# A change to a kernel

A Trainium2 kernel in raw Bass for eight cores. Each change is traced through the code before it is run; then its result is given, and at the end why.

## The inputs

From the reference program:

~~~python
D_MODEL = 1024
BATCH = 32
SEQ = 256
DEPTH = 4
DEC_BATCH = 2
DEC_SEQ = 1024
GRID_W = 64
N_MIXERS = 2
EXPAND = 2
D_INNER = EXPAND * D_MODEL
CONV_K = 31
RET_HEADS = 4
RET_DK = D_MODEL // RET_HEADS
RET_DV = D_INNER // RET_HEADS
CHUNK = 128
ROPE_BASE = 10000.0
EPS = 1e-6
N_CONV = (DEPTH + 1) // 2
N_RET = DEPTH // 2
def setup_inputs(seed: int = 0) -> dict:
    key = jax.random.key(seed)
    ks = jax.random.split(key, 24)
    f32 = jnp.float32
    nrm = lambda k, shape, s: jax.random.normal(k, shape, f32) * s
    base_decay = np.log(-np.log(1.0 - 2.0 ** (-5.0 - np.arange(RET_HEADS)))).astype(np.float32)
    return {
        "x_prompt": nrm(ks[0], (BATCH, SEQ, D_MODEL), 1.0),
        "x_sample": nrm(ks[1], (DEC_BATCH, DEC_SEQ, D_MODEL), 1.0),
        "c": nrm(ks[2], (DEC_BATCH, D_MODEL), 1.0),
        "state_ret": nrm(ks[3], (DEC_BATCH, N_RET, 2, RET_HEADS, RET_DK, RET_DV), 0.5),
        "c_ctx": nrm(ks[4], (D_MODEL,), 1.0),
        "ada_w": nrm(ks[5], (DEPTH, D_MODEL, 3 * D_MODEL), D_MODEL ** -0.5),
        "ada_b": nrm(ks[6], (DEPTH, 3 * D_MODEL), 0.01),
        "norm_g": 1.0 + nrm(ks[7], (DEPTH, D_MODEL), 0.01),
        "final_norm_g": 1.0 + nrm(ks[8], (D_MODEL,), 0.01),
        "conv_w_in": nrm(ks[9], (N_CONV, D_MODEL, 3 * D_INNER), D_MODEL ** -0.5),
        "conv_dw": nrm(ks[10], (N_CONV, CONV_K, D_INNER), CONV_K ** -0.5),
        "conv_dw_b": nrm(ks[11], (N_CONV, D_INNER), 0.01),
        "conv_ln_g": 1.0 + nrm(ks[12], (N_CONV, D_INNER), 0.01),
        "conv_ln_b": nrm(ks[13], (N_CONV, D_INNER), 0.01),
        "conv_w_out": nrm(ks[14], (N_CONV, D_INNER, D_MODEL), D_INNER ** -0.5),
        "ret_w_in": nrm(ks[15], (N_RET, D_MODEL, 2 * D_MODEL + 2 * D_INNER), D_MODEL ** -0.5),
        "ret_log_decay": jnp.asarray(base_decay)[None, None, :] + nrm(ks[16], (N_RET, 2, RET_HEADS), 0.1),
        "ret_gn_g": 1.0 + nrm(ks[17], (N_RET, D_INNER), 0.01),
        "ret_w_out": nrm(ks[18], (N_RET, D_INNER, D_MODEL), D_INNER ** -0.5),
    }
~~~

## The kernel

This version passes the check below. Parts that the changes do not touch are left out, as marked.

~~~python
import numpy as np
from contextlib import ExitStack
import concourse.bass as bass
import concourse.mybir as mybir
from concourse.bass_utils import run_bass_kernel_spmd
F32 = mybir.dt.float32
BF16 = mybir.dt.bfloat16
AF = mybir.ActivationFunctionType
ALU = mybir.AluOpType
D = 1024
DI = 2048
T = 1280
SEG = 256
NSEG = 5
KW = 31
NPH = 4
# ... lines 17 to 19 left out
SEGM = 64
H = 4
NL = 4
EPS = 1e-6
BLKS = [(0, 512), (512, 512), (1024, 256)]
BI = range(3)
UPW = NSEG * SEGW
YW = NSEG * SEGM
# ... lines 28 to 35 left out
    def mark(self, key):
        self.n += self.step
        self.table[key] = self.n
        return self.sem, self.step
# ... lines 40 to 45 left out
    def wait_ge(self, count, key):
        v = count.at(key)
        if v > self.passed.get(count.name, 0):
            self.passed[count.name] = v
            self.e.wait_ge(count.sem, v)
class Banks:
    def __init__(self):
        self.where = {}
# ... lines 54 to 59 left out
        return self.put(key, min(ring, key=lambda b: (self.age.get(b, 0), b)))
# ... lines 61 to 63 left out
        before = self.holder.get(bank)
        self.holder[bank] = key
        self.where[key] = bank
        return bank, before
class Draft:
    def wait_ge(self, sem, v):
        return self
    def then_inc(self, sem, v):
        return self
    def matmul(self, *a, **k):
        return self
# ... lines 75 to 144 left out
def build_program():
# ... lines 146 to 150 left out
    prm_d = din("prm", [128, NPRM])
# ... lines 152 to 154 left out
    cdw_d = din("cdw", [2, 128, 64 * NTAP * NPH])
# ... lines 156 to 163 left out
    with ExitStack() as es:
        def sb(name, shape, dt):
            return es.enter_context(nc.sbuf_tensor(name, shape, dt))
        XT = sb("XT", [128, 8, T], F32)
        HT = sb("HT", [128, 8, T], BF16)
        PRM = sb("PRM", [128, NPRM], F32)
        CONDT = sb("CONDT", [128, 16], F32)
        SCT = sb("SCT", [128, 8, 2], BF16)
# ... lines 172 to 178 stand in the diff
        WB = [sb(f"WB{i}", [128, 4096], BF16) for i in range(2)]
        ADA = [sb(f"ADA{i}", [128, 8, 128], BF16) for i in range(2)]
        RSB = sb("RSB", [128, 512], F32)
        TF = [sb(f"TF{i}", [128, 512], F32) for i in range(4)]
        TB = [sb(f"TB{i}", [128, 512], BF16) for i in range(4)]
        FST = [sb(f"FST{i}", [128, 2, 512], F32) for i in range(2)]
        SMALL = sb("SMALL", [128, 64], F32)
        LG = sb("LG", [128, 24], F32)
        EPSC = sb("EPSC", [128, 1], F32)
        COLS = sb("COLS", [128, 4, 8], F32)
        ARF = sb("ARF", [128, 3584], F32)
        AR = sb("AR", [128, 38016], BF16)
        ps = [es.enter_context(nc.psum_tensor(f"ps{i}", [128, 512], F32)) for i in range(8)]
        psb = [ps[i][:].bitcast(BF16) for i in range(8)]
        PSTAT = 5
        PSTATS = (5, 4, 5)
        CONV = (0, 1, 2, 3, 4, 6, 7)
        TAIL = (0, 1, 2, 3, 6, 7)
        STEPS = [(ft, bi) for bi in BI for ft in range(8)]
        ALL = tuple(range(8))
# ... lines 199 to 213 left out
        TAPS = ARF[:, 0:64 * NTAP * NPH]
# ... lines 215 to 217 left out
        V = [AR[:, i * 5120:(i + 1) * 5120].rearrange("p (t v) -> p t v", t=10) for i in range(2)]
        R1 = AR[:, 10240:15360].rearrange("p (r t) -> p r t", r=4)
        KS = AR[:, 15360:20480].rearrange("p (t w k) -> p t w k", t=10, w=2)
        ST = [AR[:, 20480 + i * 4096:24576 + i * 4096].rearrange("p (r d v) -> p r d v", r=4, d=2) for i in range(2)]
        QS = AR[:, 28672:32768].rearrange("p (r w d t) -> p r w d t", r=4, w=2, d=2)
        SG = AR[:, 32768:37888].rearrange("p (t v) -> p t v", t=10)
        PT = [x.rearrange("p (j i) -> p j i", j=2) for x in (TB[0][:], TB[1][:], TB[2][:], TB[3][:], RSB[:].bitcast(BF16)[:, 0:512])]
        COS = ARF[:, 0:1024]
        SIN = ARF[:, 1024:2048]
        DT = ARF[:, 2048:2560]
        WQ = ARF[:].bitcast(BF16)[:, 5120:5632].rearrange("p (w i) -> p w i", w=2)
        E1 = ARF[:, 2816:2944]
        E2 = ARF[:, 2944:3072]
        DIJ = ARF[:, 3072:3200]
        FS = [FST[0], FST[1]]
# ... lines 233 to 238 stand in the diff
            o, ww = POFF[name]
            return PRM[:, o + a:o + a + (ww - a if w is None else w)]
        isS = prm("isS")
        def x_done(l, kt, bi):
            return ("free", ("o", l, kt, bi) if l % 2 == 0 else ("o", l, H - 1, kt, bi))
        def rsb(l, bi):
            t0, n = BLKS[bi]
# ... lines 246 to 250 left out
        def conv_out(ct, bi):
            a, w = 128 * bi, BLKS[bi][1] // 4
            return C[:, ct, :, a:a + w]
        def by_phase(tile, bi):
            return tile[:, :BLKS[bi][1]].rearrange("p (f t) -> p f t", f=NPH)
        def chunks_of(rows):
            return rows.rearrange("p t (f m) -> p f t m", f=NPH)
        pe_done = Count(nc, "pe_done")
        act_done = Count(nc, "act_done")
        dve_done = Count(nc, "dve_done")
        pool_done = Count(nc, "pool_done")
# ... lines 262 to 275 left out
        c_in = [Count(nc, f"c_in{k}", 16) for k in range(2)]
        rope_in = Count(nc, "rope_in", 16)
        ext_in = [Count(nc, f"ext_in{k}", 16) for k in range(2)]
        st_out = [[Count(nc, f"st_out{d}{k}", 16) for k in range(2)] for d in range(2)]
        y_out = [Count(nc, f"y_out{k}", 16) for k in range(4)]
        counts = [pe_done, act_done, dve_done, pool_done, prm_in, cond_in, *wo_in, wo3_in, *wx_in, *wg_in, *cwo_in, rope_in, taps_in, *u4_in, *c_in,
                  *x_in, *ada0_in, *wa_in, *wb_in, *ada_in, *ext_in, *st_out[0], *st_out[1], *y_out]
        banks = Banks()
        def ada_slot(l, ot):
            return ot % 4
# ... lines 286 to 295 stand in the diff
            return wx_in[ct - 2] if l == 0 and ct in (2, 3) else wa_in[ct % 2]
        def mods_after(pr, k):
            return 0 if pr == 0 and k < 3 else 2 if k == 3 and 1 <= pr <= 5 else 1
        GATES = [(ct, bi) for ct in range(12) for bi in BI] + [(ct, bi) for bi in BI for ct in range(12, 16)]
        def gate_weights(ct):
            return WA[ct // 2 % 2][:, ct % 2]
        def todo_of(l):
            return [(l, ot) for ot in range(16, 24) if l % 2 == 0] + [(l + 1, ot) for ot in range(24 if l % 2 == 0 else 16) if l < 3]
        def tensor_program(e):
            q = Stream(e)
            todo = []
            def claim(key, at=None, ring=None):
                bank, before = banks.take_of(key, ring) if at is None else banks.put(key, at)
                for c in (act_done, dve_done):
                    if ("free", before) in c.table:
                        q.wait_ge(c, ("free", before))
                return ps[bank]
            def mod_group(l, ot):
                pm = claim(("mod", l, ot), ring=ALL if l == 2 and ot < 16 else CONV if l or ot >= 16 else TAIL)
# ... lines 315 to 325 left out
            def mod_drain(k):
                for _ in range(min(k, len(todo))):
                    mod_group(*todo.pop(0))
            def rms_sum(l, kt, bi):
                n = BLKS[bi][1]
                pst = claim(("ms", l, bi), at=PSTATS[bi]) if kt == 0 else ps[PSTATS[bi]]
                q.wait_ge(pool_done, "ones")
                q.wait_ge(act_done, ("sq", l, bi, kt))
                e.matmul(pst[:, :n], lhsT=ONESD[:], rhs=TB[kt % 4][:, :n], start=(kt == 0), stop=(kt == 7)).then_inc(*pe_done.mark(("sqmm", l, bi, kt)))
# ... lines 335 to 337 left out
            def conv_ab(l, ct, bi):
                t0, n = BLKS[bi]
                for w_, name in ((0, "a"), (1, "b")):
                    pa = claim((name, l, ct, bi), ring=CONV)
                    q.wait_ge(ab_in(l, ct), ("ab", l, ct))
                    q.wait_ge(act_done, ("ht", l, bi, 7))
# ... lines 344 to 358 left out
            def tail(l, out, last_zt=None):
                for i, (ft, bi) in enumerate(STEPS):
                    out(ft, bi)
                    if i >= 3:
                        rms_sum(l + 1, *STEPS[i - 3])
                    if i == 4 and last_zt is not None:
                        last_zt()
                for kt, bi in STEPS[-3:]:
                    rms_sum(l + 1, kt, bi)
            def conv_layer(l):
# ... lines 369 to 372 left out
                for pr in range(8):
                    if pr + 1 < 8:
                        for k in range(2):
                            for bi in BI:
                                conv_ab(l, 2 * pr + 2 + k, bi)
                            mod_drain(mods_after(pr, k))
# ... lines 379 to 403 stand in the diff
                q.wait_ge(cwo_in[ft], l)
                q.wait_ge(dve_done, ("z", l, 12, bi))
                for c in range(15):
                    if c > 12:
                        q.wait_ge(dve_done, ("z", l, c, bi))
                    e.matmul(by_phase(po, bi), lhsT=wv[:, c, :], rhs=conv_out(c, bi), start=(c == 0), stop=False)
                q.wait_ge(dve_done, ("z", l, 15, bi))
                e.matmul(by_phase(po, bi), lhsT=wv[:, 15, :], rhs=conv_out(15, bi), start=False, stop=True).then_inc(*pe_done.mark(("o", l, ft, bi)))
            def ret_qk(l, h, which, bi):
                t0, n = BLKS[bi]
                for x in range(2):
                    pq = claim(("qk", l, h, which, bi, x), ring=ALL if h else CONV)
                    q.wait_ge(act_done, ("ht", l, bi, 7))
# ... lines 417 to 421 left out
            def ret_vg(l, h, which, t):
                pv = claim(("vg", l, h, which, t), ring=ALL if (h, which) != (0, 0) else CONV)
                q.wait_ge(act_done, ("ht", l, t // 4, 7))
# ... lines 425 to 428 left out
                e.matmul(pv[:], lhsT=HT[:, 7, t * 128:(t + 1) * 128], rhs=wv[:, 7, :], start=False, stop=True).then_inc(*pe_done.mark(("vg", l, h, which, t)))
# ... lines 430 to 453 left out
            def ret_kv(l, h, d, r):
                for dkt in range(2):
                    pp = claim(("kv", l, h, d, r, dkt), ring=ALL)
                    q.wait_ge(act_done, ("ks", l, h, r))
                    q.wait_ge(act_done, ("free", ("vg", l, h, 0, 2 * r + 1)))
                    e.matmul(pp[:], lhsT=KS[:, 2 * r, d, dkt * 128:(dkt + 1) * 128], rhs=V[h % 2][:, 2 * r, :], start=True, stop=False)
                    e.matmul(pp[:], lhsT=KS[:, 2 * r + 1, d, dkt * 128:(dkt + 1) * 128], rhs=V[h % 2][:, 2 * r + 1, :], start=False, stop=True).then_inc(*pe_done.mark(("kv", l, h, d, r, dkt)))
            def ret_o(l, h, r):
                for c in range(2):
# ... lines 463 to 466 left out
                    last = e.matmul(po[:], lhsT=PT[r][:, 1, c * 128:(c + 1) * 128], rhs=V[h % 2][:, 2 * r, :], start=False, stop=(r == 4))
                    if r < 4:
                        q.wait_ge(dve_done, ("qs", l, h, r))
                        for d in range(2):
                            q.wait_ge(act_done, ("st", l, h, d, r))
                            for dkt in range(2):
                                last = e.matmul(po[:], lhsT=QS[:, r, d, dkt, c * 128:(c + 1) * 128], rhs=ST[d][:, r, dkt, :], start=False, stop=(d == 1 and dkt == 1))
                    last.then_inc(*pe_done.mark(("ro", l, h, t)))
# ... lines 475 to 483 left out
            def ret_out(l, h, ft, bi):
# ... lines 485 to 488 left out
                if h < 3:
                    q.wait_ge(wo_in[ft // 2 % 2], (l, h, ft // 2))
# ... lines 491 to 497 left out
            def ret_layer(l):
# ... lines 499 to 503 left out
                for h in range(H):
                    ret_kt(l, h, 0)
                    ret_kt(l, h, 3)
                    for s in range(NSEG):
# ... lines 508 to 520 left out
                        if h == H - 1:
                            mod_drain(2)
                    for r in range(NSEG):
# ... lines 524 to 535 left out
                        if h == H - 1:
                            mod_drain(1)
                mod_drain(1)
# ... lines 539 to 551 left out
        def scalar_program(e):
            q = Stream(e)
            def rms_square(l, kt, bi):
# ... lines 555 to 567 left out
                e.activation(out=TB[kt % 4][:, :n], in_=XT[:, kt, t0:t0 + n], func=AF.Square).then_inc(*act_done.mark(("sq", l, bi, kt)))
            def rms_rs(l, bi):
                n = BLKS[bi][1]
                q.wait_ge(pe_done, ("sqmm", l, bi, 7))
                q.wait_ge(pool_done, "ones")
# ... lines 573 to 575 left out
                e.activation(out=rs, in_=ps[PSTATS[bi]][:, :n], func=AF.Ln, bias=EPSC[:], scale=1.0).then_inc(*act_done.mark(("free", ("ms", l, bi))))
                q.wait_ge(act_done, ("free", ("ms", l, bi)))
                e.activation(out=rs, in_=rs, func=AF.Exp, scale=-0.5).then_inc(*act_done.mark(("rs", l, bi)))
            def rms_ht(l, kt, bi):
# ... lines 580 to 582 left out
                if l % 2 == 0:
                    to, of = HT[:, kt, t0:t0 + n], TF[kt % 4][:, :n]
                else:
                    to = chunks_of(HT[:, kt, t0:t0 + n].rearrange("p (t i) -> p t i", i=128))
                    of = TF[kt % 4][:, :n].rearrange("p (f t m) -> p f t m", t=n // 128, m=32)
                e.activation(out=to, in_=of, func=AF.Identity, bias=sh, scale=1.0).then_inc(*act_done.mark(("ht", l, bi, kt)))
# ... lines 589 to 592 left out
            def conv_sigmoid(l, ct, bi):
                n = BLKS[bi][1]
                i = AB.index((ct, bi))
# ... lines 596 to 599 left out
                if i >= 2:
                    q.wait_ge(dve_done, ("free", ("a", l) + AB[i - 2]))
                e.activation(out=SIG[i % 2][:, :n], in_=ps[banks.where[("b", l, ct, bi)]][:, :n], func=AF.Sigmoid).then_inc(*act_done.mark(("free", ("b", l, ct, bi))))
            def conv_evict(l, j, ct):
                c, sl = ct % 2, ct // 2 % 2
                for g in range(4):
                    q.wait_ge(pe_done, ("y", l, ct, g))
# ... lines 607 to 620 stand in the diff
                    if i == 1 and last_z is not None:
                        last_z()
                    if i == 11:
                        rms_rs(l + 1, 0)
                    if i >= 12 and l + 1 < NL:
                        rms_ht(l + 1, *STEPS[i - 12])
                    if i == 19:
                        rms_rs(l + 1, 1)
                if l + 1 < NL:
                    for kt in range(4, 8):
                        rms_ht(l + 1, kt, 1)
                rms_rs(l + 1, 2)
                if l + 1 < NL:
                    for kt in range(8):
                        rms_ht(l + 1, kt, 2)
            def conv_layer(l, j):
# ... lines 637 to 644 left out
                        for kt in range(8):
                            rms_ht(l, kt, 2)
                for pr in range(8):
                    if pr + 1 < 8:
                        for ct in (2 * pr + 2, 2 * pr + 3):
                            for bi in BI:
# ... lines 651 to 658 stand in the diff
                    e.activation(out=m2[:, :n], in_=m2[:, :n], func=AF.Ln).then_inc(*act_done.mark(("cln", l, bi)))
                    q.wait_ge(act_done, ("cln", l, bi))
                    e.activation(out=RS[:, BLKS[bi][0]:BLKS[bi][0] + n], in_=m2[:, :n], func=AF.Exp, scale=-0.5).then_inc(*act_done.mark(("crs", l, bi)))
                for i, (ct, bi) in enumerate(GATES):
                    t0, n = BLKS[bi]
                    q.wait_ge(pe_done, ("g", l, ct, bi))
                    if i >= 2:
                        q.wait_ge(dve_done, ("z", l) + GATES[i - 2])
                    e.activation(out=TB[2 * (i % 2)][:, :n], in_=ps[banks.where[("g", l, ct, bi)]][:, :n], func=AF.Silu).then_inc(*act_done.mark(("free", ("g", l, ct, bi))))
                    q.wait_ge(dve_done, ("t1", l, ct, bi))
                    e.activation(out=TB[2 * (i % 2) + 1][:, :n], in_=TF[i % 4][:, :n], func=AF.Silu, scale=prm("lng", j * 16 + ct, 1), bias=prm("lnb", j * 16 + ct, 1)).then_inc(*act_done.mark(("yb", l, ct, bi)))
                ret_columns(l + 1, j)
                ret_decays(l + 1, 0)
                tail(l)
            def ret_columns(l, j):
                q.wait_ge(prm_in, "prm")
                e.activation(out=LG[:, 0:8], in_=prm("ld", j * 8, 8), func=AF.Exp).then_inc(*act_done.mark(("lg0", l)))
                q.wait_ge(dve_done, ("lg", l))
                for h in range(H):
                    lgf, lgb = LG[:, h:h + 1], LG[:, 4 + h:5 + h]
                    e.activation(out=COLS[:, h, 0:1], in_=prm("c127mp"), func=AF.Exp, scale=lgf)
                    e.activation(out=COLS[:, h, 1:2], in_=prm("c255mp"), func=AF.Exp, scale=lgf)
                    e.activation(out=COLS[:, h, 2:3], in_=prm("cp"), func=AF.Exp, scale=lgb)
                    e.activation(out=COLS[:, h, 3:4], in_=prm("c128pp"), func=AF.Exp, scale=lgb)
                    e.activation(out=COLS[:, h, 4:5], in_=lgf, func=AF.Exp, scale=256.0)
                    e.activation(out=COLS[:, h, 5:6], in_=lgb, func=AF.Exp, scale=256.0).then_inc(*act_done.mark(("cols", l, h)))
            def ret_decays(l, h):
# ... lines 686 to 692 left out
                e.activation(out=E2, in_=prm("dneg"), func=AF.Exp, scale=lgb).then_inc(*act_done.mark(("e2", l, h)))
# ... lines 694 to 698 left out
                e.activation(out=WQ[:, 1, 128:256], in_=prm("row128mi"), func=AF.Exp, scale=lgb).then_inc(*act_done.mark(("decays", l, h)))
            def ret_r1(l, h, which):
                t0, n = BLKS[2]
                for x in range(2):
                    q.wait_ge(pe_done, ("qk", l, h, which, 2, x))
                    e.activation(out=R1[:, which * 2 + x, t0:t0 + n], in_=ps[banks.where[("qk", l, h, which, 2, x)]][:, :n], func=AF.Copy,
                                 scale=0.0625 if which else 1.0).then_inc(*act_done.mark(("free", ("qk", l, h, which, 2, x))))
                act_done.table[("r1", l, h, which, 2)] = act_done.n
            def ret_v(l, h, t):
# ... lines 708 to 710 left out
                e.activation(out=V[h % 2][:, t, :], in_=ps[banks.where[("vg", l, h, 0, t)]][:], func=AF.Copy).then_inc(*act_done.mark(("free", ("vg", l, h, 0, t))))
            def ret_gate(l, h, t):
# ... lines 713 to 715 left out
                e.activation(out=SG[:, t, :], in_=ps[banks.where[("vg", l, h, 1, t)]][:], func=AF.Silu).then_inc(*act_done.mark(("free", ("vg", l, h, 1, t))))
            def ret_ks(l, h, r):
# ... lines 718 to 725 left out
                e.activation(out=KS[:, 2 * r + 1, 1, :], in_=pb[:, 256:512], func=AF.Identity, scale=COLS[:, h, 3:4]).then_inc(*act_done.mark(("free", ("kt", l, h, r))))
                act_done.table[("ks", l, h, r)] = act_done.n
            def ret_state(l, h, d, r):
# ... lines 729 to 734 left out
                e.activation(out=ST[d][:, r], in_=FS[d][:], func=AF.Identity, scale=isS).then_inc(*act_done.mark(("st", l, h, d, r)))
            def ret_last_state(l, h):
                for d in range(2):
                    q.wait_ge(dve_done, ("s", l, h, d, 0 if d else 3))
                    for dkt in range(2):
# ... lines 740 to 742 left out
                        e.activation(out=FS[d][:, dkt, :], in_=ps[banks.where[k]][:], func=AF.Copy).then_inc(*act_done.mark(("free", k)))
                    act_done.table[("s", l, h, d, 4)] = act_done.n
            def ret_sqrt(l, h, r):
# ... lines 746 to 748 left out
                e.activation(out=SMALL[:, b0 + 16:b0 + 18], in_=mv[:, :, 1], func=AF.Sqrt, bias=EPSC[:], scale=1.0).then_inc(*act_done.mark(("sd", l, h, r)))
# ... lines 750 to 813 left out
        def vector_program(e):
            q = Stream(e)
            todo = []
            def pbank(key):
                return ps[banks.where[key]]
            def mod_add(l, ot):
                q.wait_ge(pe_done, ("mod", l, ot))
                e.tensor_tensor(out=MODS[l][:, ot, :], in0=pbank(("mod", l, ot))[:, 0:2], in1=prm("adab", l * 24 + ot, 1).broadcast_to([128, 2]), op=ALU.add).then_inc(*dve_done.mark(("free", ("mod", l, ot))))
                if l > 0 and ot == (23 if l % 2 else 15):
                    q.wait_ge(dve_done, ("free", ("mod", l, ot)))
                    e.tensor_scalar(out=GMS[l][:], in0=MODS[l][:, 8:16, :], scalar1=1.0, scalar2=None, op0=ALU.add).then_inc(*dve_done.mark(("gm1", l)))
                    q.wait_ge(dve_done, ("gm1", l))
                    e.tensor_tensor(out=GMS[l][:], in0=GMS[l][:], in1=prm("ng", l * 8, 8).unsqueeze(2).broadcast_to([128, 8, 2]), op=ALU.mult).then_inc(*dve_done.mark(("gm", l)))
            def first_scale(kt):
                q.wait_ge(dve_done, ("free", ("mod", 0, 8 + kt)))
                e.scalar_tensor_tensor(out=GMS[0][:, kt, :], in0=MODS[0][:, 8 + kt, :], scalar=1.0, in1=prm("ng", kt, 1).broadcast_to([128, 2]), op0=ALU.add, op1=ALU.mult).then_inc(*dve_done.mark(("gm", 0, kt)))
            def mod_drain(k):
                for _ in range(min(k, len(todo))):
                    mod_add(*todo.pop(0))
            def rms_scale(l, kt, bi):
# ... lines 834 to 842 left out
                if l < NL:
                    q.wait_ge(dve_done, ("gm", l) if l else ("gm", l, kt))
                    if bi > 0 or kt >= 4:
                        q.wait_ge(act_done, ("ht", l, bi, kt - 4) if kt >= 4 else ("ht", l, bi - 1, kt + 4))
                elif bi > 0 or kt >= 4:
                    q.wait_ge(y_out[kt % 4], (bi, kt - 4) if kt >= 4 else (bi - 1, kt + 4))
                e.scalar_tensor_tensor(out=TF[kt % 4][:, :n], in0=XT[:, kt, t0:t0 + n], scalar=g, in1=rsb(l, bi), op0=ALU.mult, op1=ALU.mult).then_inc(*dve_done.mark(("xn", l, bi, kt)))
            def conv_band(l, ct, g):
# ... lines 851 to 855 left out
                e.tensor_tensor(out=DGM[ct % 2][:, g].rearrange("p j (f c) -> p (j f) c", c=32), in0=ID32[:].unsqueeze(1).broadcast_to([128, 36, 32]),
                                in1=w.unsqueeze(2).broadcast_to([128, 36, 32]), op=ALU.mult).then_inc(*dve_done.mark(("dg", l, ct, g)))
            def conv_u(l, ct, bi):
                n = BLKS[bi][1]
                c, sl = ct % 2, ct // 2 % 2
                i = AB.index((ct, bi))
                q.wait_ge(pe_done, ("a", l, ct, bi))
                q.wait_ge(act_done, ("free", ("b", l, ct, bi)))
                if ct >= 4:
                    q.wait_ge(u4_in[sl], ("u4", l, ct // 2 - 2))
                to = UP[sl][:, c, :, segments(bi), LPAD:LPAD + SEGM]
                a = pbank(("a", l, ct, bi))[:, :n].rearrange("p (f s m) -> p f s m", f=NPH, m=SEGM)
                b = SIG[i % 2][:, :n].rearrange("p (f s m) -> p f s m", f=NPH, m=SEGM)
                e.tensor_tensor(out=to, in0=a, in1=b, op=ALU.mult).then_inc(*dve_done.mark(("free", ("a", l, ct, bi))))
            def conv_pads(l, ct):
                u = UP[ct // 2 % 2][:, ct % 2]
# ... lines 872 to 894 stand in the diff
                e.tensor_scalar(out=m2[:, :n], in0=m2[:, :n], scalar1=0.0, scalar2=EPS, op0=ALU.max, op1=ALU.add).then_inc(*dve_done.mark(("cvar", l, bi)))
# ... lines 896 to 901 stand in the diff
                i = GATES.index((ct, bi))
                q.wait_ge(act_done, ("yb", l, ct, bi))
                e.tensor_tensor(out=conv_out(ct, bi), in0=by_phase(TB[2 * (i % 2) + 1], bi), in1=by_phase(TB[2 * (i % 2)], bi), op=ALU.mult).then_inc(*dve_done.mark(("z", l, ct, bi)))
            def out_add(l, key, ft, bi):
                t0, n = BLKS[bi]
                q.wait_ge(pe_done, key)
                e.scalar_tensor_tensor(out=XT[:, ft, t0:t0 + n], in0=pbank(key)[:, :n], scalar=MODS[l][:, 16 + ft, cond_of(bi):cond_of(bi) + 1], in1=XT[:, ft, t0:t0 + n], op0=ALU.mult, op1=ALU.add).then_inc(*dve_done.mark(("free", key)))
            def tail(l, add):
                for i, (ft, bi) in enumerate(STEPS):
                    add(ft, bi)
                    if i >= 12:
                        rms_scale(l + 1, *STEPS[i - 12])
                for kt, bi in STEPS[12:]:
                    rms_scale(l + 1, kt, bi)
            def conv_layer(l, j):
                if l > 0:
                    q.wait_ge(pe_done, ("zt", l - 1, H - 1, 4))
                q.wait_ge(pool_done, ("up0", l))
# ... lines 920 to 929 left out
                for pr in range(7):
                    for k in range(2):
                        ct = 2 * pr + 2 + k
                        for bi in BI:
                            conv_u(l, ct, bi)
                        conv_pads(l, ct)
                        mod_drain(mods_after(pr, k))
# ... lines 937 to 946 stand in the diff
                conv_var(l, 2)
                conv_shift(l, 1)
                conv_shift(l, 2)
                for i, (ct, bi) in enumerate(GATES):
                    t0, n = BLKS[bi]
                    if i >= 4:
                        q.wait_ge(act_done, ("yb", l) + GATES[i - 4])
                    q.wait_ge(dve_done, ("nmr", l, 2))
                    e.tensor_tensor(out=by_phase(TF[i % 4], bi), in0=conv_out(ct, bi), in1=by_phase(RS[:, t0:t0 + n], bi), op=ALU.mult).then_inc(*dve_done.mark(("t0", l, ct, bi)))
                    q.wait_ge(dve_done, ("t0", l, ct, bi))
                    e.tensor_tensor(out=TF[i % 4][:, :n], in0=TF[i % 4][:, :n], in1=NMR[:, t0:t0 + n], op=ALU.add).then_inc(*dve_done.mark(("t1", l, ct, bi)))
                    if i >= 1:
                        conv_z(l, *GATES[i - 1])
# ... lines 960 to 963 left out
                tail(l, lambda ft, bi: out_add(l, ("o", l, ft, bi), ft, bi))
            def ret_columns(l):
                q.wait_ge(act_done, ("lg0", l))
                e.tensor_scalar(out=LG[:, 16:24], in0=LG[:, 0:8], scalar1=1.0, scalar2=None, op0=ALU.mult).then_inc(*dve_done.mark(("lg2", l)))
                q.wait_ge(dve_done, ("lg2", l))
                e.tensor_scalar(out=LG[:, 0:8], in0=LG[:, 16:24], scalar1=-1.0, scalar2=None, op0=ALU.mult)
                e.tensor_scalar(out=LG[:, 8:16], in0=LG[:, 16:24], scalar1=-128.0, scalar2=None, op0=ALU.mult)
                e.tensor_tensor(out=DIJ, in0=prm("dpos"), in1=prm("dneg"), op=ALU.subtract).then_inc(*dve_done.mark(("lg", l)))
                for h in range(H):
                    q.wait_ge(act_done, ("cols", l, h))
                    e.tensor_scalar(out=COLS[:, h, 4:6], in0=COLS[:, h, 4:6], scalar1=isS, scalar2=None, op0=ALU.mult).then_inc(*dve_done.mark(("colsS", l, h)))
            def ret_decays(l, h):
                q.wait_ge(act_done, ("e2", l, h))
                e.tensor_tensor(out=E1, in0=E1, in1=prm("mge"), op=ALU.mult)
                e.tensor_tensor(out=E2, in0=E2, in1=prm("mle"), op=ALU.mult).then_inc(*dve_done.mark(("m2", l, h)))
# ... lines 979 to 982 left out
                e.tensor_tensor(out=DT[:, 256:384], in0=E1, in1=E2, op=ALU.add).then_inc(*dve_done.mark(("dt", l, h)))
            def ret_rope(l, h, which, bi):
# ... lines 985 to 993 left out
                else:
                    q.wait_ge(act_done, ("ht", l, 2, 7))
                for y, (a, b) in enumerate(((k1, k2), (k2, k1))):
                    e.scalar_tensor_tensor(out=TF[0][:, :n], in0=pbank(a)[:, :n], scalar=ks, in1=COS[:, t0:t0 + n], op0=ALU.mult, op1=ALU.mult).then_inc(*dve_done.mark((m, y, 0)))
                    e.scalar_tensor_tensor(out=TF[1][:, :n], in0=pbank(b)[:, :n], scalar=ks, in1=SIN[:, t0:t0 + n], op0=ALU.mult, op1=ALU.mult).then_inc(*dve_done.mark((m, y, 1)))
                    q.wait_ge(dve_done, (m, y, 1))
                    e.tensor_tensor(out=R1[:, which * 2 + y, t0:t0 + n], in0=TF[0][:, :n], in1=TF[1][:, :n], op=ALU.add if y else ALU.subtract).then_inc(*dve_done.mark((m, y, 2)))
# ... lines 1001 to 1003 left out
            def ret_pt(l, h, r):
# ... lines 1005 to 1011 left out
                e.tensor_tensor(out=PT[r].rearrange("p j i -> p (j i)"), in0=pbank(("sc", l, h, r))[:], in1=DT, op=ALU.mult).then_inc(*dve_done.mark(("pt", l, h, r)))
                dve_done.table[("free", ("sc", l, h, r))] = dve_done.n
            def ret_qs(l, h, r):
# ... lines 1015 to 1020 left out
                e.tensor_tensor(out=QS[:, r, 1], in0=qv, in1=WQ[:, 1].unsqueeze(1).broadcast_to([128, 2, 256]), op=ALU.mult).then_inc(*dve_done.mark(("qs", l, h, r)))
            def ret_state(l, h, d, r):
# ... lines 1023 to 1026 left out
                for dkt in range(2):
                    k = ("kv", l, h, d, r, dkt)
                    q.wait_ge(pe_done, k)
                    if not first:
                        q.wait_ge(st_out[d][dkt], (l, h, before))
                        q.wait_ge(dve_done, ("free", ("kv", l, h, d, before, dkt)))
                    e.scalar_tensor_tensor(out=FS[d][:, dkt, :], in0=FS[d][:, dkt, :], scalar=COLS[:, h, 4 + d:5 + d], in1=pbank(k)[:], op0=ALU.mult, op1=ALU.add).then_inc(*dve_done.mark(("free", k)))
                dve_done.table[("s", l, h, d, r)] = dve_done.n
            def ret_norm(l, h, r):
# ... lines 1036 to 1039 left out
                for c in range(2):
                    q.wait_ge(pe_done, ("ro", l, h, 2 * r + c))
                    e.bn_stats(out=st6[c], in_=pbank(("ro", l, h, 2 * r + c))[:]).then_inc(*dve_done.mark(("bs6", l, h, r, c)))
# ... lines 1043 to 1045 left out
                for c in range(2):
# ... lines 1047 to 1051 left out
                    q.wait_ge(act_done, ("free", ("vg", l, h, 1, t)))
                    q.wait_ge(dve_done, ("mv", l, h, r))
                    e.scalar_tensor_tensor(out=TF[2 + c][:], in0=pbank(("ro", l, h, t))[:], scalar=mv[c][:, 0:1], in1=SG[:, t, :], op0=ALU.subtract, op1=ALU.mult).then_inc(*dve_done.mark(("free", ("ro", l, h, t))))
                q.wait_ge(act_done, ("sd", l, h, r))
                e.reciprocal(out=sd, in_=sd).then_inc(*dve_done.mark(("rsd", l, h, r)))
            def ret_layer(l):
# ... lines 1058 to 1060 left out
                for h in range(H):
                    for s in range(NSEG):
                        if s > 0 and h in (1, 2):
                            for ft in (2 * s - 2, 2 * s - 1):
                                for bi in BI:
                                    out_add(l, ("o", l, h - 1, ft, bi), ft, bi)
# ... lines 1067 to 1071 left out
                        if h == H - 1:
                            mod_drain(2)
                    for r in range(NSEG):
# ... lines 1075 to 1079 left out
                                if bi < 2:
                                    ret_rope(l, h + 1, which, bi)
                        else:
                            for ft in OUTS[r]:
                                for bi in BI:
                                    out_add(l, ("o", l, h - 1, ft, bi), ft, bi)
# ... lines 1086 to 1091 stand in the diff
            for kt in range(8):
                mod_add(0, 8 + kt)
                first_scale(kt)
                mod_add(0, kt)
                rms_scale(0, kt, 0)
            for l in range(NL):
# ... lines 1098 to 1102 left out
        def gpsimd_program(e):
# ... lines 1104 to 1121 left out
            def mod_drain(k):
                for _ in range(min(k, len(todo))):
                    mod_load(*todo.pop(0))
# ... lines 1125 to 1136 left out
            def conv_layer(l, j):
# ... lines 1138 to 1147 left out
                e.memset(WB[1][:, 0:2880], 0.0).then_inc(*pool_done.mark(("up0", l)))
                if l > 0:
                    mod_drain(4)
                    conv_wab(l, j, 2)
                    conv_wab(l, j, 3)
                for pr in range(8):
                    for k in range(2):
                        if pr < 6:
                            conv_wab(l, j, 2 * pr + 4 + k)
                        if pr < 7:
                            mod_drain(mods_after(pr, k))
                    if (l, pr) == (0, 0):
                        mod_drain(4)
                    for k in range(2):
                        mod_drain(mods_after(pr, 2 + k))
# ... lines 1163 to 1166 left out
            def conv_wo(l, j, ft):
                q.wait_ge(pe_done, ("y", l, 15, 3))
                if ft == 7:
                    q.wait_ge(c_in[0], ("c", l, 6))
                e.dma_start(out=CWO[ft], in_=cwout_d[j, ft], max_dma_last_dim=4096).then_inc(*cwo_in[ft].mark(l))
# ... lines 1172 to 1194 left out
            def ret_layer(l, j):
# ... lines 1196 to 1209 left out
                mod_drain(14)
                for c in (2, 3):
                    ret_wo(l, j, 2, c)
                    mod_drain(1)
                q.wait_ge(pe_done, ("sc", l, 3, 4))
                q.wait_ge(dve_done, ("qs", l, 3, 2))
# ... lines 1216 to 1223 stand in the diff
            for l in range(NL):
                todo.extend(todo_of(l))
                if l % 2 == 0:
                    conv_layer(l, l // 2)
                else:
                    ret_layer(l, l // 2)
        def sync_program(e):
# ... lines 1231 to 1236 left out
            def conv_layer(l, j):
# ... lines 1238 to 1242 left out
                for pr in range(9):
                    sl = pr % 2
                    if pr < 8:
                        for ct in (2 * pr, 2 * pr + 1):
                            q.wait_ge(dve_done, ("pads", l, ct))
                            q.wait_ge(dve_done, ("free", ("a", l, ct, 2)))
                        if pr >= 2:
                            q.wait_ge(pe_done, ("y", l, 2 * pr - 3, 3))
                        for g in range(4):
                            for f in range(NPH):
                                e.dma_start(out=U4F[sl][32 * f:32 * f + 32, :, g, :], in_=UPF[sl][32 * g:32 * g + 32, :, f, :]).then_inc(*u4_in[sl].mark(("u4", l, pr)))
# ... lines 1254 to 1260 stand in the diff
                q.wait_ge(dve_done, ("t1", l - 1, 15, 2))
                q.wait_ge(pe_done, ("g", l - 1, 0, 0))
                e.dma_start(out=ARF[:, 0:2048], in_=rope_d.rearrange("p a t -> p (a t)")).then_inc(*rope_in.mark(l))
                for h in range(H):
                    for d in (1, 0):
                        if h > 0:
                            for dkt in range(2):
                                q.wait_ge(st_out[d][dkt], (l, h - 1, 4))
                        e.dma_start(out=FST[d][:], in_=ext_d[j, d, h].rearrange("(t p) v -> p t v", p=128)).then_inc(*ext_in[d].mark((l, h)))
# ... lines 1270 to 1272 left out
            e.dma_start(out=PRM[:], in_=prm_d[:]).then_inc(*prm_in.mark("prm"))
            e.dma_start(out=CONDT[:], in_=cond_d[:]).then_inc(*cond_in.mark("cond"))
            for bi, (t0, n) in enumerate(BLKS):
# ... lines 1276 to 1283 left out
            for bi, (t0, n) in enumerate(BLKS):
                for kt in range(8):
                    q.wait_ge(dve_done, ("xn", NL, bi, kt))
                    e.dma_start(out=yT_v[:, kt, t0:t0 + n], in_=TF[kt % 4][:, :n]).then_inc(*y_out[kt % 4].mark((bi, kt)))
# ... lines 1288 to 1372 left out
~~~

## The check

Each version is built for the chip and then run in the instruction-level simulator with its race detector on. The run must end, and the outputs must be finite and agree with the reference within bounds. A version can fail by a data race, a semaphore race, a deadlock, NaN or inf, wrong values, a read of memory that it has not written, or a refusal by the build. The simulator fills memory that was never written with NaN and refuses most reads of bytes that still belong to an earlier tile.

## Change 1, to the kernel above

~~~diff
--- before.py
+++ after.py
@@ -172,7 +172,7 @@
         IDB = sb("IDB", [128, 128], BF16)
         ID32 = sb("ID32", [128, 32], BF16)
         ONESD = sb("ONESD", [128, 128], BF16)
-        ONESI = sb("ONESI", [128, 128], BF16)
+        ONESI = sb("ONESI", [128, 4, 128], BF16)
         MODS = [sb(f"MOD{i}", [128, 24, 2], F32) for i in range(NL)]
         GMS = [sb(f"GM{i}", [128, 8, 2], F32) for i in range(NL)]
         WA = [sb(f"WA{i}", [128, 2, 8, 128], BF16) for i in range(2)]
@@ -233,6 +233,7 @@
         WO3 = AR[:, 10240:14336].rearrange("p (c n) -> p c n", c=4)
         CADA = [ADA[0][:], ADA[1][:]] + [FST[i][:].rearrange("p d v -> p (d v)").bitcast(BF16)[:, k * 1024:(k + 1) * 1024].rearrange("p (k m) -> p k m", k=8) for i in range(1) for k in range(2)]
         WADA = [WB[0][:, k * 1024:(k + 1) * 1024].rearrange("p (k m) -> p k m", k=8) for k in range(4)]
+        PARTS = [FST[1][:].rearrange("p d v -> p (d v)").bitcast(BF16)[:, i * 320:(i + 1) * 320] for i in range(4)]
         SIG = [FST[1][:, i, :] for i in range(2)]
         WO = [ADA[i][:].rearrange("p k m -> p (k m)").rearrange("p (c n) -> p c n", c=4) for i in range(2)]
         def prm(name, a=0, w=None):
@@ -286,10 +287,7 @@
         def ada_tile(l, ot):
             return (WADA if l == 2 and ot < 16 else CADA)[ada_slot(l, ot)]
         PAIR0 = [(ct, bi) for bi in BI for ct in range(2)]
-        SUMS = [(bi, ct) for cts in (range(12), range(12, 16)) for bi in BI for ct in cts]
         AB = PAIR0 + [(ct, bi) for ct in range(2, 16) for bi in BI]
-        def sq_done(l, i):
-            return (dve_done if i % 2 else act_done), ("csq", l) + SUMS[i]
         def ab_weights(l, ct, w):
             return CADA[2 * (ct - 2) + w] if l == 0 and ct in (2, 3) else WA[ct % 2][:, w]
         def ab_in(l, ct):
@@ -379,25 +377,29 @@
                     for k in range(2):
                         conv_dw(l, 2 * pr + k)
                         mod_drain(mods_after(pr, 2 + k))
-                for bi in BI:
-                    claim(("mean", l, bi), ring=CONV)
-                    claim(("c2", l, bi), ring=CONV)
-                for i, (bi, ct) in enumerate(SUMS):
-                    n = BLKS[bi][1]
-                    p1, p2 = ps[banks.where[("mean", l, bi)]], ps[banks.where[("c2", l, bi)]]
-                    for k in range(2):
-                        q.wait_ge(c_in[k], ("c", l, (4 if ct < 12 else 6) + k))
-                    e.matmul(by_phase(p1, bi), lhsT=ONESI[:], rhs=conv_out(ct, bi), start=(ct == 0), stop=(ct == 15)).then_inc(*pe_done.mark(("meanmm", l, bi, ct)))
-                    q.wait_ge(*sq_done(l, i))
-                    e.matmul(p2[:, :n], lhsT=ONESI[:], rhs=TB[i % 4][:, :n], start=(ct == 0), stop=(ct == 15)).then_inc(*pe_done.mark(("csqmm", l, i)))
-                for ct, bi in GATES:
+                conv_gates(l, GATES[:2])
+                conv_sums(l)
+                conv_gates(l, GATES[2:])
+                tail(l, lambda ft, bi: conv_o(l, ft, bi))
+            def conv_gates(l, tiles):
+                for ct, bi in tiles:
                     t0, n = BLKS[bi]
                     pg = claim(("g", l, ct, bi), ring=CONV)
                     q.wait_ge(wg_in[ct % 4], ("g", l, ct))
                     for kt in range(7):
                         e.matmul(pg[:, :n], lhsT=gate_weights(ct)[:, kt, :], rhs=HT[:, kt, t0:t0 + n], start=(kt == 0), stop=False)
                     e.matmul(pg[:, :n], lhsT=gate_weights(ct)[:, 7, :], rhs=HT[:, 7, t0:t0 + n], start=False, stop=True).then_inc(*pe_done.mark(("g", l, ct, bi)))
-                tail(l, lambda ft, bi: conv_o(l, ft, bi))
+            def conv_sums(l):
+                for bi, (t0, n) in enumerate(BLKS):
+                    w = n // 4
+                    for x, name in enumerate(("mean", "c2")):
+                        pv = claim((name, l, bi), ring=ALL)
+                        q.wait_ge(dve_done, "onesi")
+                        q.wait_ge(dve_done, ("low", l, x))
+                        for f in range(NPH):
+                            e.matmul(pv[:, f * w:(f + 1) * w], lhsT=ONESI[:, f], rhs=PARTS[2 * x][:, 128 * bi:128 * bi + w], start=True, stop=False)
+                            last = e.matmul(pv[:, f * w:(f + 1) * w], lhsT=ONESI[:, f], rhs=PARTS[2 * x + 1][:, 128 * bi:128 * bi + w], start=False, stop=True)
+                        last.then_inc(*pe_done.mark((name, l, bi)))
             def conv_o(l, ft, bi):
                 wv = CWO[ft].rearrange("p (c m) -> p c m", c=16)
                 po = claim(("o", l, ft, bi), ring=TAIL)
@@ -607,14 +609,11 @@
                     if ct >= 4:
                         q.wait_ge(c_in[sl], ("c", l, ct // 2 - 2))
                     e.activation(out=Y4[sl][:, c, g, :], in_=ps[banks.where[("y", l, ct, g)]][:, :YW], func=AF.Identity,
+                                 bias=prm("dwb", j * 64 + ct * 4 + g, 1), scale=1.0).then_inc(*act_done.mark(("y4", l, ct, g)))
+                    if ct > 0:
+                        q.wait_ge(dve_done, ("sumsq", l, ct - 1, g))
+                    e.activation(out=TB[g][:, :YW], in_=ps[banks.where[("y", l, ct, g)]][:, :YW], func=AF.Square,
                                  bias=prm("dwb", j * 64 + ct * 4 + g, 1), scale=1.0).then_inc(*act_done.mark(("free", ("y", l, ct, g))))
-            def conv_square(l, i):
-                bi, ct = SUMS[i]
-                for k in range(2):
-                    q.wait_ge(c_in[k], ("c", l, (4 if ct < 12 else 6) + k))
-                if i >= 4:
-                    q.wait_ge(pe_done, ("csqmm", l, i - 4))
-                e.activation(out=by_phase(TB[i % 4], bi), in_=conv_out(ct, bi), func=AF.Square).then_inc(*act_done.mark(("csq", l, bi, ct)))
             def tail(l, last_z=None):
                 for i, (kt, bi) in enumerate(STEPS):
                     rms_square(l + 1, kt, bi)
@@ -651,8 +650,6 @@
                                 conv_sigmoid(l, ct, bi)
                     for ct in (2 * pr, 2 * pr + 1):
                         conv_evict(l, j, ct)
-                for i in range(0, 48, 2):
-                    conv_square(l, i)
                 for bi, (t0, n) in enumerate(BLKS):
                     q.wait_ge(dve_done, ("cvar", l, bi))
                     m2 = TF[2 * (bi % 2) + 1]
@@ -872,23 +869,46 @@
                 q.wait_ge(dve_done, ("free", ("a", l, ct, 1)))
                 e.tensor_scalar(out=u[:, :, 1:4, 0:LPAD], in0=u[:, :, 0:3, SEGM:SEGM + LPAD], scalar1=isS, scalar2=None, op0=ALU.mult)
                 e.tensor_scalar(out=u[:, :, 0:3, SEGM + LPAD:SEGW], in0=u[:, :, 1:4, LPAD:2 * LPAD], scalar1=isS, scalar2=None, op0=ALU.mult).then_inc(*dve_done.mark(("pads", l, ct)))
-            def conv_square(l, i):
-                bi, ct = SUMS[i]
-                for k in range(2):
-                    q.wait_ge(c_in[k], ("c", l, (4 if ct < 12 else 6) + k))
-                if i >= 4:
-                    q.wait_ge(pe_done, ("csqmm", l, i - 4))
-                e.tensor_tensor(out=by_phase(TB[i % 4], bi), in0=conv_out(ct, bi), in1=conv_out(ct, bi), op=ALU.mult).then_inc(*dve_done.mark(("csq", l, bi, ct)))
+            def conv_total(l, j, ct, g):
+                acc = TF[g % 2][:, :YW]
+                y = pbank(("y", l, ct, g))[:, :YW]
+                bias = prm("dwb", j * 64 + ct * 4 + g, 1)
+                q.wait_ge(act_done, ("free", ("y", l, ct, g)))
+                if ct == 0 and g < 2:
+                    e.tensor_scalar(out=acc, in0=y, scalar1=bias, scalar2=None, op0=ALU.add).then_inc(*dve_done.mark(("free", ("y", l, ct, g))))
+                else:
+                    q.wait_ge(dve_done, ("free", ("y", l, ct, g - 2) if g > 1 else ("y", l, ct - 1, g + 2)))
+                    e.scalar_tensor_tensor(out=acc, in0=y, scalar=bias, in1=acc, op0=ALU.add, op1=ALU.add).then_inc(*dve_done.mark(("free", ("y", l, ct, g))))
+            def conv_total_sq(l, ct, g):
+                acc = TF[2 + g % 2][:, :YW]
+                q.wait_ge(act_done, ("free", ("y", l, ct, g)))
+                if ct == 0 and g < 2:
+                    e.tensor_copy(out=acc, in_=TB[g][:, :YW]).then_inc(*dve_done.mark(("sumsq", l, ct, g)))
+                else:
+                    q.wait_ge(dve_done, ("sumsq", l, ct, g - 2) if g > 1 else ("sumsq", l, ct - 1, g + 2))
+                    e.tensor_tensor(out=acc, in0=TB[g][:, :YW], in1=acc, op=ALU.add).then_inc(*dve_done.mark(("sumsq", l, ct, g)))
+            def conv_halves(l):
+                for x, key in enumerate(("y", "sumsq")):
+                    a, b = TF[2 * x][:, :YW], TF[2 * x + 1][:, :YW]
+                    hi, lo = PARTS[2 * x], PARTS[2 * x + 1]
+                    q.wait_ge(dve_done, ("sumsq", l, 15, 3))
+                    q.wait_ge(dve_done, ("free", ("a", l, 15, 2)))
+                    e.tensor_tensor(out=a, in0=a, in1=b, op=ALU.add).then_inc(*dve_done.mark(("total", l, x)))
+                    q.wait_ge(dve_done, ("total", l, x))
+                    e.tensor_copy(out=hi, in_=a).then_inc(*dve_done.mark(("high", l, x)))
+                    q.wait_ge(dve_done, ("high", l, x))
+                    e.tensor_tensor(out=lo, in0=a, in1=hi, op=ALU.subtract).then_inc(*dve_done.mark(("low", l, x)))
             def conv_var(l, bi):
                 t0, n = BLKS[bi]
                 mu, m2 = TF[2 * (bi % 2)], TF[2 * (bi % 2) + 1]
-                q.wait_ge(pe_done, ("meanmm", l, bi, 15))
+                q.wait_ge(pe_done, ("mean", l, bi))
+                q.wait_ge(dve_done, ("low", l, 1))
                 if bi == 2:
                     q.wait_ge(dve_done, ("nmr", l, 0))
                 e.tensor_copy(out=mu[:, :n], in_=pbank(("mean", l, bi))[:, :n]).then_inc(*dve_done.mark(("free", ("mean", l, bi))))
                 q.wait_ge(dve_done, ("free", ("mean", l, bi)))
                 e.tensor_tensor(out=m2[:, :n], in0=mu[:, :n], in1=mu[:, :n], op=ALU.mult).then_inc(*dve_done.mark(("mu2", l, bi)))
-                q.wait_ge(pe_done, ("csqmm", l, SUMS.index((bi, 15))))
+                q.wait_ge(pe_done, ("c2", l, bi))
                 q.wait_ge(dve_done, ("mu2", l, bi))
                 e.tensor_tensor(out=m2[:, :n], in0=pbank(("c2", l, bi))[:, :n], in1=m2[:, :n], op=ALU.subtract).then_inc(*dve_done.mark(("free", ("c2", l, bi))))
                 q.wait_ge(dve_done, ("free", ("c2", l, bi)))
@@ -896,6 +916,9 @@
             def conv_shift(l, bi):
                 t0, n = BLKS[bi]
                 q.wait_ge(act_done, ("crs", l, bi))
+                if bi == 2:
+                    for k in range(2):
+                        q.wait_ge(c_in[k], ("c", l, 6 + k))
                 e.scalar_tensor_tensor(out=NMR[:, t0:t0 + n], in0=TF[2 * (bi % 2)][:, :n], scalar=-1.0, in1=RS[:, t0:t0 + n], op0=ALU.mult, op1=ALU.mult).then_inc(*dve_done.mark(("nmr", l, bi)))
             def conv_z(l, ct, bi):
                 t0, n = BLKS[bi]
@@ -937,10 +960,15 @@
                     for k in range(2):
                         for g in range(4):
                             conv_band(l, 2 * pr + 2 + k, g)
+                            conv_total(l, j, 2 * pr + k, g)
+                            conv_total_sq(l, 2 * pr + k, g)
                         mod_drain(mods_after(pr, 2 + k))
-                mod_drain(2)
-                for i in range(1, 48, 2):
-                    conv_square(l, i)
+                for ct in (14, 15):
+                    for g in range(4):
+                        conv_total(l, j, ct, g)
+                        conv_total_sq(l, ct, g)
+                    mod_drain(1)
+                conv_halves(l)
                 conv_var(l, 0)
                 conv_var(l, 1)
                 conv_shift(l, 0)
@@ -1086,6 +1114,11 @@
                             mod_drain(1)
                 mod_drain(1)
                 tail(l, lambda ft, bi: out_add(l, ("o", l, H - 1, ft, bi), ft, bi))
+            e.memset(ONESI[:], 0.0).then_inc(*dve_done.mark("zeros"))
+            q.wait_ge(dve_done, "zeros")
+            for f in range(3):
+                e.memset(ONESI[32 * f:32 * f + 32, f], 1.0 / DI)
+            e.memset(ONESI[96:128, 3], 1.0 / DI).then_inc(*dve_done.mark("onesi"))
             q.wait_ge(prm_in, "prm")
             e.tensor_copy(out=IDB[:], in_=prm("ident")).then_inc(*dve_done.mark("idb"))
             e.tensor_copy(out=ID32[:], in_=prm("id32")).then_inc(*dve_done.mark("id32"))
@@ -1216,8 +1249,7 @@
                 e.dma_start(out=WO3.rearrange("p c n -> p (c n)"), in_=rwout_d[j, 3], max_dma_last_dim=4096).then_inc(*wo3_in.mark(l))
                 mod_drain(6)
             e.memset(ONESD[:], 1.0 / D)
-            e.memset(EPSC[:], EPS)
-            e.memset(ONESI[:], 1.0 / DI).then_inc(*pool_done.mark("ones"))
+            e.memset(EPSC[:], EPS).then_inc(*pool_done.mark("ones"))
             for k in range(4):
                 for o in (8 + 2 * k, 2 * k):
                     e.dma_start(out=ADA0[:, o:o + 2], in_=adaw_d[0, o:o + 2].rearrange("o p x -> p o x")).then_inc(*ada0_in[k].mark("w"))
@@ -1254,7 +1286,7 @@
                     if pr >= 1:
                         c0, s0 = 2 * pr - 2, (pr - 1) % 2
                         for g in range(4):
-                            q.wait_ge(act_done, ("free", ("y", l, c0 + 1, g)))
+                            q.wait_ge(act_done, ("y4", l, c0 + 1, g))
                             for f in range(NPH):
                                 e.dma_start(out=C[32 * g:32 * g + 32, c0:c0 + 2, f, :], in_=Y4[s0][32 * f:32 * f + 32, :, g, :]).then_inc(*c_in[s0].mark(("c", l, pr - 1)))
             def ret_layer(l, j):
~~~

### Trace

1. The diff in order.
- `ONESI` becomes `[128, 4, 128]` BF16, which is 768 bytes more per partition.
- `PARTS` is four 320-column BF16 views of `FST[1]`.
- `SUMS` and `sq_done` go.
- On the PE, the 96 sum matmuls become `conv_gates(GATES[:2])`, `conv_sums` (48 matmuls, ring `ALL`), then `conv_gates(GATES[2:])`.
- On ACT, `conv_evict` marks `y4`, then squares the bank into `TB[g]` and marks `free y`. `conv_square` goes.
- On DVE come `conv_total` (TF[0], TF[1]), `conv_total_sq` (TF[2], TF[3]), `conv_halves`, new waits in `conv_var` and `conv_shift`, and the `ONESI` memsets.
- Pool drops its `ONESI` memset, and `ones` moves to `EPSC`.
- Sync waits on `y4`.

2. Space. The printed tensors without PRM are XT 40960, HT 20480, AR 76032, ARF 14336, WB 16384, ADA 4096, RSB 2048, TF 8192, TB 4096, FST 8192, WA 8192 and about 2.4 KB of small ones, so about 205.4 KB. With 768 more, about 208 KiB (about 212,800 bytes) leaves room for about 1,650 fp32 columns in PRM. NPRM is not printed. The uses that show (ident 128, four 128-wide masks, adab 96, dwb 128, rows and norms) come to roughly 1300. No overflow shows, although the sum cannot be finished.

3. `ONESI`. The DVE memsets all of it to 0 and waits on `zeros`. It then writes 1/DI at partitions 0, 32, 64 and 96 for f=0..3, and the last memset marks `onesi`. The first three have no increment, but the Trainium skill's page on PSUM calls the VectorE queue strict FIFO and they are disjoint from each other. The PE waits `onesi`. Pool's `ones` still follows `ONESD` on each core, and an instruction completes only when all eight cores are done.

4. Arithmetic. Do the rows summed match the phases? The C DMA sends Y4 partitions `32*f:32*f+32` to phase f and puts group g on C's partitions 32g. So one y bank holds (f, 32 channels), and adding over 16 ct and 4 g, then over 32 partitions of phase f, covers 2048 channels. Columns are 128*bi to 128*bi+w: 0..128, 128..256, 256..320, which is YW = 320. Output columns f*w give the (f t) order that `RS` is read in through `by_phase`. The scale is 1/DI. High and low halves keep the fp32 sum approximately. The values agree.

5. Accumulation groups. In one bank f=0 does start, then add, and f=1 starts again. The start clears the bits of the whole bank, but f=0's pair is complete by then and only bits are cleared, not data. Each second matmul adds onto its own just-set columns. At f=3 every column of n (512 or 256) has been written.

6. The y bank. ACT reads it twice, then the DVE reads it after `q.wait_ge(act_done, ("free", ("y", l, ct, g)))`. Does the next PE claim wait for both? `claim` loops over `act_done` and `dve_done`, and both tables now hold `("free", ("y", ...))`. ACT and DVE never overlap in that bank. The DVE takes one PSUM input with a PRM scalar, which is legal.

7. TB and TF. Square at ct=1, g=0 waits `sumsq(0,0)`, and at ct=15, g=3 waits `sumsq(14,3)`. At ct=0 the older readers of TB are the `sqmm` matmuls, which ACT passed in `rms_rs`. TF at ct=0 was last read by `rms_ht`, earlier on ACT than the awaited Square. Accumulation chains through `y(ct,g-2)` or `y(ct-1,g+2)`. `conv_halves` waits `sumsq(15,3)`, later on the same counter than every total. `conv_var` overwrites TF[0..3] only after `low(l,1)`. ACT's gates write TB after `cvar`, which follows all TB reads.

8. PARTS over SIG. The four parts use bytes 0..2560 of `FST[1]`, so both SIG halves. The last SIG reader is `conv_u(15,2)`, and `conv_halves` waits `("free", ("a", l, 15, 2))`. The PE waits `low(l,x)`, which follows `high`. The next writer is the `ext_d` DMA in the following layer. Sync first waits `t1(l-1,15,2)`, and the DVE reaches that only after waiting PE `c2(l,2)`. The order holds.

9. Deadlock in the pair loop. Take pr=3. PE: ab(8), ab(9), dw(6), dw(7). ACT: sigmoids of 8 and 9, then evicts of 6 and 7. DVE: `conv_u` of 8 and 9, then bands of 8 and 9 interleaved with totals of 6 and 7. Evict 6 waits `sumsq(5,g)`, done on the DVE in pr=2. Evict (7,g) waits `sumsq(6,g)`, which needs only evict (6,g). PE claims go seven back in ring CONV, and the DVE drains in the PE's order. At pr=7 both sides run 14, one mod, 15, one mod: `mods_after(7,2)` and `mods_after(7,3)` give 1. No cycle.

10. The sums' claims. After y(15,0..3), one mod, g(0,0) and g(0,1), the seven CONV banks hold exactly those. Ring `ALL` adds bank 5, the oldest, for mean0. The other five take y(15,0..3) and the mod. Would a sum wait for a gate, whose Silu follows `cvar`? No: if the mod list is empty, y(14,3) to y(15,3) are the five. g(0,2) then takes g(0,0)'s bank, freed after `cvar`, and by then all sums are issued. The claim of bank 5 by the next `ms` waits for `free mean` on the DVE.

11. C, Y4, RS, NMR. The removed squares carried the DVE's `c_in` waits. They now sit in `conv_shift(l, 2)` for 6 and 7, and every gate waits `nmr(l,2)` before reading C, so C is ordered on the DVE. The PE reads C in `conv_o` after `z(l,12,bi)`. RS and nmr 0 and 1 are now written possibly before those DMAs end. Their placement lines are left out. A wait just at bi=2 fits an NMR whose last columns alone share bytes with a Y4 slot, but it is not printed. CWO placement is also left out; its load still waits `y(15,3)`.

12. Sync. `("y4", l, c0+1, g)` follows the Identity of c0 and of c0+1 on ACT's FIFO, so Y4 is complete. Y4 reuse still waits `c_in`. No printed line still names `meanmm`, `csqmm` or `csq`.

13. Weighing. No fault was found in printed lines. The riskiest new access is PARTS over SIG's bytes, closed by the wait on `("free", ("a", l, 15, 2))` and by the DVE's wait on `c2`. What remains open is the unseen placement of RS and NMR against Y4, and the space sum. The forecast is a pass.

Verdict before the run: it passes the check (chance of passing: 83 in 100).

### Result

The version passed the check.

## Why change 1 passed

A near version failed with a data race:

~~~text
RaceCondition: Serialization hazard (Pool instruction with Q7 core 0 writing SBUF partitions 32-47 then Pool instruction with Q7 core 2 writing SBUF partitions 32-47): the earlier instruction is Pool instruction #9 and engine Pool is only synchronized with Pool instructions through #7 when the current instruction issues; two Q7 cores both reading, or both writing, the same 16 SBUF partitions at the same time can corrupt data and hang the Pool engine (seen on trn2 hardware). Make the Pool engine wait for the earlier instruction's completion before it issues the current one.
Earlier instruction:
[cut]
~~~

From that version to this one (the hunks that bear on the fault; 3 others are left out):

~~~diff
--- before.py
+++ after.py
@@ -395,5 +395,5 @@
                     for x, name in enumerate(("mean", "c2")):
                         pv = claim((name, l, bi), ring=ALL)
-                        q.wait_ge(pool_done, "ones")
+                        q.wait_ge(dve_done, "onesi")
                         q.wait_ge(dve_done, ("low", l, x))
                         for f in range(NPH):
@@ -1116,4 +1115,9 @@
                 mod_drain(1)
                 tail(l, lambda ft, bi: out_add(l, ("o", l, H - 1, ft, bi), ft, bi))
+            e.memset(ONESI[:], 0.0).then_inc(*dve_done.mark("zeros"))
+            q.wait_ge(dve_done, "zeros")
+            for f in range(3):
+                e.memset(ONESI[32 * f:32 * f + 32, f], 1.0 / DI)
+            e.memset(ONESI[96:128, 3], 1.0 / DI).then_inc(*dve_done.mark("onesi"))
             q.wait_ge(prm_in, "prm")
             e.tensor_copy(out=IDB[:], in_=prm("ident")).then_inc(*dve_done.mark("idb"))
@@ -1246,10 +1250,5 @@
                 mod_drain(6)
             e.memset(ONESD[:], 1.0 / D)
-            e.memset(EPSC[:], EPS)
-            e.memset(ONESI[:], 0.0).then_inc(*pool_done.mark("zeros"))
-            q.wait_ge(pool_done, "zeros")
-            for f in range(3):
-                e.memset(ONESI[32 * f:32 * f + 32, f], 1.0 / DI)
-            e.memset(ONESI[96:128, 3], 1.0 / DI).then_inc(*pool_done.mark("ones"))
+            e.memset(EPSC[:], EPS).then_inc(*pool_done.mark("ones"))
             for k in range(4):
                 for o in (8 + 2 * k, 2 * k):
~~~

The place most easily broken is building the per-phase `ONESI`: one memset over 128 partitions, then pieces starting at partitions 0, 32, 64 and 96.

The near version issued these from Pool. In a Pool compute instruction the Q7 cores count from the operand's start partition, so core 0 writes 32-47 in the piece starting at 32, while core 2 writes them in an instruction starting at 0. The message states the deciding rule: two cores must not both write the same 16 partitions unless Pool waits for the earlier instruction.

The message gives synchronization through #7 and an earlier #9. That fits `q.wait_ge(pool_done, "zeros")` covering the zero memset as #7, the f=0 piece as #8 and the f=1 piece as #9 (likely). The later instruction is cut; it is likely a later start-0 Pool write such as `e.memset(WB[1][:, 0:2880], 0.0)`. Nothing printed makes Pool wait for the pieces first.

In the passing version the vector queue issues all five memsets, with `q.wait_ge(dve_done, "zeros")` between the fill and the pieces, and the PE waits `q.wait_ge(dve_done, "onesi")`. Pool keeps `ONESD` and `EPSC`, both starting at partition 0, so each core keeps its own partitions.

On a chip. No chip run of this version is shown, and a pass in the simulator leaves that open.

The trace in hindsight. The forecast was right. Step 3 carries the deciding place: it orders the zero fill, the four pieces and the PE's wait. It does not ask what the start partitions 32, 64 and 96 would mean on Pool, so the reason for moving the memsets goes unstated.

Recounted: 768 added bytes, 48 sum matmuls and 2560 bytes of `PARTS` all hold.

Steps 2 and 11 left doubts resting on unprinted lines: NPRM, and where RS, NMR and CWO lie. The build settles space, and the detector reported no race over that placement in this run.

To carry over. When a constant tile is filled in pieces that start at different partitions, check which engine issues them: on Pool, a piece whose start partition differs from that of a later Pool compute instruction that also writes the same 16 partitions needs a completion wait or an explicit drain between the two.
